# A change to a kernel

A Trainium2 kernel in raw Bass for eight cores. Each change is traced through the code before it is run; then its result is given, and at the end why.

## The reference

~~~python
import math
import jax, jax.numpy as jnp
from jax import lax
import numpy as np
D_MODEL = 1024
BATCH = 4
SEQ = 8192
DEPTH = 1
D_A = D_MODEL
D_B = D_MODEL
CONV_A_WIDTH = 3
CONV_B_WIDTH = 31
D_FF = 4 * D_MODEL
N_GROUPS = 16
LN_EPS = 1e-5
ALPHA = (2.0 * DEPTH) ** 0.25
BETA = (8.0 * DEPTH) ** -0.25
W_IN_COLS = 3 * D_A + 2 * D_B + 2 * D_MODEL
kernel_name = "hybrid_shortconv_conformer_gated_deepnorm"
def layernorm(x, gamma, beta):
    xf = x.astype(jnp.float32)
    mu = jnp.mean(xf, axis=-1, keepdims=True)
    var = jnp.mean(jnp.square(xf - mu), axis=-1, keepdims=True)
    y = (xf - mu) * lax.rsqrt(var + LN_EPS)
    y = y * gamma.astype(jnp.float32) + beta.astype(jnp.float32)
    return y.astype(x.dtype)
def causal_depthwise_conv(x, w):
    k = w.shape[0]
    c = x.shape[-1]
    return lax.conv_general_dilated(
        x, w[:, None, :].astype(x.dtype),
        window_strides=(1,),
        padding=[(k - 1, 0)],
        dimension_numbers=("NWC", "WIO", "NWC"),
        feature_group_count=c,
    )
def setup_inputs(seed: int = 0) -> dict:
    key = jax.random.key(seed)
    ks = jax.random.split(key, 20)
    f32 = jnp.float32
    nrm = lambda k, shape, scale: jax.random.normal(k, shape, f32) * scale
    return {
        "x": jax.random.normal(ks[0], (BATCH, SEQ, D_MODEL), f32),
        "w_in": nrm(ks[1], (D_MODEL, W_IN_COLS), D_MODEL ** -0.5),
        "conv_a_w": nrm(ks[2], (CONV_A_WIDTH, D_A), CONV_A_WIDTH ** -0.5),
        "w_out_a": nrm(ks[3], (D_A, D_MODEL), BETA * D_A ** -0.5),
        "conv_b_w": nrm(ks[4], (CONV_B_WIDTH, D_B), CONV_B_WIDTH ** -0.5),
        "conv_b_bias": nrm(ks[5], (D_B,), 0.02),
        "ln_b_gamma": 1.0 + nrm(ks[6], (D_B,), 0.02),
        "ln_b_beta": nrm(ks[7], (D_B,), 0.02),
        "w_out_b": nrm(ks[8], (D_B, D_MODEL), BETA * D_B ** -0.5),
        "w_o": nrm(ks[9], (D_MODEL, D_MODEL), BETA * D_MODEL ** -0.5),
        "ln1_gamma": 1.0 + nrm(ks[10], (D_MODEL,), 0.02),
        "ln1_beta": nrm(ks[11], (D_MODEL,), 0.02),
        "w_up": nrm(ks[12], (D_MODEL, D_FF), D_MODEL ** -0.5),
        "w_down": nrm(ks[13], (D_FF, D_MODEL), BETA * D_FF ** -0.5),
        "ln2_gamma": 1.0 + nrm(ks[14], (D_MODEL,), 0.02),
        "ln2_beta": nrm(ks[15], (D_MODEL,), 0.02),
    }
def token_mixer(x, w_in, conv_a_w, w_out_a, conv_b_w, conv_b_bias,
                ln_b_gamma, ln_b_beta, w_out_b, w_o):
    p = jnp.einsum("bsd,dc->bsc", x, w_in)
    splits = np.cumsum([D_A, D_A, D_A, D_B, D_B, D_MODEL])
    b_a, c_a, v_a, val_b, gate_b, g_a, g_b = jnp.split(p, splits, axis=-1)
    y_a = b_a * causal_depthwise_conv(c_a * v_a, conv_a_w)
    y_a = jnp.einsum("bsc,cd->bsd", y_a, w_out_a)
    u = val_b * jax.nn.sigmoid(gate_b)
    u = causal_depthwise_conv(u, conv_b_w) + conv_b_bias.astype(u.dtype)
    u = jax.nn.silu(layernorm(u, ln_b_gamma, ln_b_beta))
    y_b = jnp.einsum("bsc,cd->bsd", u, w_out_b)
    merged = jax.nn.sigmoid(g_a) * y_a + jax.nn.sigmoid(g_b) * y_b
    return jnp.einsum("bsd,de->bse", merged, w_o)
def channel_mixer(x, w_up, w_down):
    h = jnp.square(jax.nn.relu(jnp.einsum("bsd,df->bsf", x, w_up)))
    return jnp.einsum("bsf,fd->bsd", h, w_down)
def reference(x, w_in, conv_a_w, w_out_a, conv_b_w, conv_b_bias, ln_b_gamma,
              ln_b_beta, w_out_b, w_o, ln1_gamma, ln1_beta, w_up, w_down,
              ln2_gamma, ln2_beta):
    alpha = jnp.asarray(ALPHA, dtype=x.dtype)
    for _ in range(DEPTH):
        mix = token_mixer(x, w_in, conv_a_w, w_out_a, conv_b_w, conv_b_bias,
                          ln_b_gamma, ln_b_beta, w_out_b, w_o)
        x = layernorm(alpha * x + mix, ln1_gamma, ln1_beta)
        ff = channel_mixer(x, w_up, w_down)
        x = layernorm(alpha * x + ff, ln2_gamma, ln2_beta)
    return x
~~~

## The kernel

This version passes the check below. Parts that the changes do not touch are left out, as marked.

~~~python
from contextlib import ExitStack
import numpy as np
import concourse.bass as bass
import concourse.mybir as mybir
from concourse.bass_utils import run_bass_kernel_spmd
F32 = mybir.dt.float32
BF16 = mybir.dt.bfloat16
AF = mybir.ActivationFunctionType
ALU = mybir.AluOpType
D = 1024
SEQ = 8192
BATCH = 4
NCORES = 8
TOK = 4096
T = 512
NPASS = TOK // T
HL = 32
KB = 31
KA = 3
KS = 8
KE = 6
KD = KB - 4 * KE
NUN = 3
HY = 2
RW = T + 4 * KS - 4
NW = T + KD - 1
NREP = 2
NTT = 3
ALPHA = float(2.0 ** 0.25)
EPS = 1e-5
NS = 4
WPAD = 64
NMAIN = 8
B0, S30, WO0, A0, UP0, DN0 = 0, 4, 12, 14, 20, 28
NBLK = 36
class Sched:
    def __init__(self, nc, stack):
        self.nc = nc
        self.stack = stack
        self.sems = []
        self.streams = {k: [] for k in ("pe", "act", "dve", "pool", "sp")}
        self.eng_sem = {k: self.new_sem("e_" + k) for k in self.streams}
        self.eng_cnt = {k: 0 for k in self.streams}
        self.waited = {k: {} for k in self.streams}
        self.dma_cnt = {}
        self.buf_w = {}
        self.buf_r = {}
    def new_sem(self, name):
        h = self.stack.enter_context(self.nc.semaphore(name))
        self.sems.append(h)
        return len(self.sems) - 1
    def _waits(self, eng, reads, writes):
        deps = {}
        def add(tok):
            k, v = tok
            if eng == "pe" and k == self.eng_sem["pe"]:
                return
            if deps.get(k, 0) < v:
                deps[k] = v
# ... lines 60 to 74 left out
    def _commit(self, tok, reads, writes):
        for b in reads:
            d = self.buf_r.setdefault(b, {})
            if d.get(tok[0], 0) < tok[1]:
                d[tok[0]] = tok[1]
        for b in writes:
            self.buf_w[b] = tok
            self.buf_r[b] = {}
    def op(self, eng, fn, reads=(), writes=()):
        waits = self._waits(eng, reads, writes)
        self.eng_cnt[eng] += 1
        tok = (self.eng_sem[eng], self.eng_cnt[eng])
        self.streams[eng].append((waits, fn, (tok[0], 1)))
        self._commit(tok, reads, writes)
    def dma(self, eng, semkey, out, in_, reads=(), writes=()):
        waits = self._waits(eng, reads, writes)
        self.dma_cnt[semkey] = self.dma_cnt.get(semkey, 0) + 16
        tok = (semkey, self.dma_cnt[semkey])
        self.streams[eng].append(
            (waits, (lambda e, o=out, i=in_: e.dma_start(out=o, in_=i)), (semkey, 16)))
        self._commit(tok, reads, writes)
    def dma_batch(self, eng, semkey, pairs, reads=(), writes=()):
        waits = self._waits(eng, reads, writes)
        for out, in_ in pairs:
            self.dma_cnt[semkey] = self.dma_cnt.get(semkey, 0) + 16
            self.streams[eng].append(
                (waits, (lambda e, o=out, i=in_: e.dma_start(out=o, in_=i)), (semkey, 16)))
            waits = []
        self._commit((semkey, self.dma_cnt[semkey]), reads, writes)
    def final_wait(self, eng, toks):
        self.streams[eng].append((list(toks), None, None))
    def emit(self, eng, e):
        for waits, fn, inc in self.streams[eng]:
            for k, v in waits:
                e.wait_ge(self.sems[k], v)
            if fn is None:
                continue
            ins = fn(e)
            if inc is not None:
                ins.then_inc(self.sems[inc[0]], inc[1])
def build_nc():
    nc = bass.Bass("TRN2", target_bir_lowering=False)
    xblk = nc.dram_tensor("xblk", [NPASS, 128, 8, T], F32, kind="ExternalInput").ap()
    xh = nc.dram_tensor("xh", [128, 8, HL], F32, kind="ExternalInput").ap()
    wblk = nc.dram_tensor("wblk", [NBLK, 128, 4096], F32, kind="ExternalInput").ap()
    cwb_d = nc.dram_tensor("cwb", [128, 8, 4 * KS], F32, kind="ExternalInput").ap()
    ident4_d = nc.dram_tensor("ident4", [128, 32], F32, kind="ExternalInput").ap()
    cwn_d = nc.dram_tensor("cwn", [128, 8, KD], F32, kind="ExternalInput").ap()
    cwa_d = nc.dram_tensor("cwa", [128, 8, KA], F32, kind="ExternalInput").ap()
    pv_d = nc.dram_tensor("pv", [128, 7, 8], F32, kind="ExternalInput").ap()
    u0d = nc.dram_tensor("u0d", [8, 128, HL + TOK], BF16).ap()
    yblk = nc.dram_tensor("yblk", [NPASS, 128, 8, T], F32, kind="ExternalOutput").ap()
    wbf = nc.dram_tensor("wbf", [NBLK, 128, 4096 + WPAD], BF16).ap()[:, :, 0:4096]
    with ExitStack() as st:
        def sb(name, shape, dt):
            return st.enter_context(nc.sbuf_tensor(name, shape, dt))
        xbf = [sb(f"xbf{i}", [128, 8, T], BF16) for i in range(2)]
        xhbf = sb("xhbf", [128, 8, HL], BF16)
        tA = [sb(f"tA{i}", [128, T], F32) for i in range(4)]
        sgt = [sb(f"sgt{i}", [128, T], F32) for i in range(2)]
        cvb = [sb(f"cvb{i}", [128, T + 2], BF16) for i in range(2)]
        cvh = sb("cvh", [128, 8, 2], BF16)
        cwrep = sb("cwrep", [128, 8, 4 * KS, 32], BF16)
        rep = [sb(f"rep{i}", [128, 4, RW], BF16) for i in range(NREP)]
        apre = sb("apre", [128, 8, T], BF16)
        u = sb("u", [128, 8, T], F32)
        sq = [sb(f"sq{i}", [128, T], F32) for i in range(2)]
        sumS = [sb(f"sumS{i}", [128, T], F32) for i in range(2)]
        sumQ = [sb(f"sumQ{i}", [128, T], F32) for i in range(2)]
        sbf = [sb(f"sbf{i}", [128, T], BF16) for i in range(2)]
        mu = [sb(f"mu{i}", [128, T], F32) for i in range(2)]
        rstd = [sb(f"rstd{i}", [128, T], F32) for i in range(2)]
        tt = [sb(f"tt{i}", [128, T], F32) for i in range(NTT)]
        bx = sb("bx", [128, 8, T], BF16)
        res = sb("res", [128, 8, T], F32)
        h = sb("h", [128, 32, T], BF16)
        xft = [sb(f"xft{i}", [128, T], F32) for i in range(4)]
        wsl = [sb(f"wsl{i}", [128, 4096], BF16) for i in range(NS)]
        cwn = sb("cwn_s", [128, 8, KD], F32)
        un = [sb(f"un{i}", [128, NW], BF16) for i in range(NUN)]
        cwa = sb("cwa_s", [128, 8, KA], F32)
        pv = sb("pv_s", [128, 7, 8], F32)
        ones = sb("ones", [128, 128], BF16)
        ps = [st.enter_context(nc.psum_tensor(f"ps{i}", [128, T], F32)) for i in range(8)]
        ident4 = xft[0][:, 0:32]
        hsm = [xft[1][:, HL * i:HL * i + HL] for i in range(2)]
        u0h = [cvb[1][:, HL * i:HL * i + HL] for i in range(8)]
        ust = [(apre[:, k, :], ("apre", k)) for k in range(8)]
        for k in range(16):
            o = (k % 2) * (T // 2)
            ust.append((res[:, k // 2, o:o + T // 2].bitcast(BF16), ("ust", k)))
        cwb = sq[1][:, 0:8 * 4 * KS].rearrange("p (j k) -> p j k", k=4 * KS)
        S = Sched(nc, st)
        wsem = [S.new_sem(f"w{i}") for i in range(NS)]
        wcsem = [S.new_sem(f"wc{i}") for i in range(NS)]
        castsem = [S.new_sem(f"c{i}") for i in range(NBLK)]
        xbsem = [S.new_sem(f"xb{i}") for i in range(2)]
        xhsem = S.new_sem("xh")
        xfsem = [S.new_sem(f"xf{i}") for i in range(8)]
# ... lines 174 to 176 left out
        unsem = [S.new_sem(f"un{i}") for i in range(NUN)]
        repsem = [S.new_sem(f"rp{i}") for i in range(NREP)]
        udsem = [[S.new_sem(f"ud{p}_{i}") for i in range(8)] for p in range(2)]
        uhsem = [S.new_sem(f"uh{i}") for i in range(8)]
# ... lines 181 to 183 left out
        LATE = 4
# ... lines 185 to 200 left out
        BG = {b: 0 for b in list(range(A0, A0 + 6)) + list(range(S30, S30 + 4))}
        BG.update({UP0 + k: 1 for k in range(4)})
        BG.update({DN0 + k: 2 for k in range(6)})
        STORE = {b: 0 for b in range(S30 + 4, A0)}
        STORE.update({b: 1 for b in range(UP0 + 4, UP0 + 7)})
        STORE.update({b: 2 for b in (UP0 + 7, DN0 + 6, DN0 + 7)})
        def convert(*blks):
            for blk in blks:
                S.dma("pool", castsem[blk], wbf[blk], wblk[blk], writes=[("wbf", blk)])
        def w_load(L):
            blk, s = seq[L], L % NS
            if occ[L] < BG[blk] if blk in BG else occ[L] <= STORE[blk]:
                S.dma("pool", wcsem[s], wsl[s][:], wblk[blk], writes=[("wsl", s)])
            else:
                S.dma("sp", wsem[s], wsl[s][:], wbf[blk],
                      reads=[("wbf", blk)], writes=[("wsl", s)])
        def w_next(expect):
            n = wstate["use"]
            assert seq[n] == expect, (n, seq[n], expect)
            wstate["use"] += 1
            lim = min(n + NS - 1, len(seq) - 1)
            while wstate["next_load"] <= lim:
                w_load(wstate["next_load"])
                wstate["next_load"] += 1
            if expect in STORE and occ[n] == STORE[expect]:
                S.dma("sp", castsem[expect], wbf[expect], wsl[n % NS][:],
                      reads=[("wsl", n % NS)],
                      writes=[("wbf", expect)])
            return n % NS
        rot = {}
        def rt(name, n):
            v = rot.get(name, 0)
            rot[name] = (v + 1) % n
            return v
        held = set()
        busy = set()
        bank_state = {"n": 0}
        def nb():
            for _ in range(NMAIN):
                b = bank_state["n"]
                bank_state["n"] = (b + 1) % NMAIN
                if b not in held and b not in busy:
                    busy.add(b)
                    return b
            raise RuntimeError("no free PSUM bank")
        def rel(*bs):
            for b in bs:
                busy.discard(b)
        def mm(bank_ap, pairs, reads, writes, start=True, stop=True):
            def fn(e, pairs=pairs, bank_ap=bank_ap, start=start, stop=stop):
                last = None
                n = len(pairs)
                for idx, (l, r) in enumerate(pairs):
                    last = e.matmul(bank_ap, lhsT=l, rhs=r,
                                    start=(start and idx == 0), stop=(stop and idx == n - 1))
                return last
            S.op("pe", fn, reads=reads, writes=writes)
        def act(out, in_, func, reads, writes, bias=0.0, scale=1.0):
            S.op("act", lambda e: e.activation(out=out, in_=in_, func=func, bias=bias, scale=scale),
                 reads=reads, writes=writes)
        def tten(eng, out, in0, in1, op, reads, writes):
            S.op(eng, lambda e: e.tensor_tensor(out=out, in0=in0, in1=in1, op=op),
                 reads=reads, writes=writes)
        def tsc(eng, out, in0, s1, s2, op0, op1, reads, writes):
            if s2 is None:
                S.op(eng, lambda e: e.tensor_scalar(out=out, in0=in0, scalar1=s1, scalar2=None, op0=op0),
                     reads=reads, writes=writes)
            else:
                S.op(eng, lambda e: e.tensor_scalar(out=out, in0=in0, scalar1=s1, scalar2=s2,
                                                    op0=op0, op1=op1),
                     reads=reads, writes=writes)
        def stt(out, in0, scalar, in1, op0, op1, reads, writes):
            S.op("dve", lambda e: e.scalar_tensor_tensor(out=out, in0=in0, scalar=scalar, in1=in1,
                                                         op0=op0, op1=op1),
                 reads=reads, writes=writes)
        def copy(eng, out, in_, reads, writes):
            S.op(eng, lambda e: e.tensor_copy(out=out, in_=in_), reads=reads, writes=writes)
        def wk(s, kc, q):
            return wsl[s][:, kc * 512 + q * 128: kc * 512 + (q + 1) * 128]
        hB = [h[:, 8 * m:8 * m + 8, :].rearrange("p a n -> p (a n)") for m in range(4)]
        def hk(m):
            return [("h", f) for f in range(8 * m, 8 * m + 8)]
        def wB(j, kc, which):
            o = kc * 512 + ((j % 2) * 2 + which) * 128
            return hB[j // 2][:, o:o + 128]
        def F_gate(i, j, bv, bgk):
            r = rt("sgt", 2)
            act(sgt[r][:], ps[bgk][:, :], AF.Tanh, reads=[("ps", bgk)], writes=[("sgt", r)], scale=0.5)
            ub, uid = ust[rt("ust", 24)]
            stt(ub, sgt[r][:], 1.0, ps[bv][:, :], ALU.add, ALU.mult,
                reads=[("ps", bv), ("sgt", r)], writes=[uid])
            rel(bv, bgk)
            S.dma("sp", udsem[i % 2][j], u0d[j, :, HL + i * T:HL + (i + 1) * T], ub,
                  reads=[uid], writes=[("u0d", i % 2, j)])
        def F_mm(i, j, bv, bgk):
            for which, b in ((0, bv), (1, bgk)):
                mm(ps[b][:, :], [(wB(j, kc, which), xbf[i % 2][:, kc, :]) for kc in range(8)],
                   reads=hk(j // 2) + [("xbf", i % 2)], writes=[("ps", b)])
# ... lines 299 to 311 left out
        FO = (2, 3, 4, 5, 6, 7, 0, 1)
        def stage_F(k, each=None):
            i = FO[k]
            js = range(8)
            if k == 0:
                js = range(2, 8)
                bks = [(nb(), nb()) for _ in range(2)]
                for j in range(2):
                    for which, b in enumerate(bks[j]):
                        mm(ps[b][:, :], [(wB(j, kc, which), xbf[i % 2][:, kc, :]) for kc in range(4)],
                           reads=["w0a", "x0a"], writes=[("ps", b)], start=True, stop=False)
                for j in range(2):
                    for which, b in enumerate(bks[j]):
                        mm(ps[b][:, :], [(wB(j, kc, which), xbf[i % 2][:, kc, :]) for kc in range(4, 8)],
                           reads=hk(0) + [("xbf", i % 2)], writes=[("ps", b)], start=False, stop=True)
                    F_gate(i, j, *bks[j])
            for j in js:
                bv, bgk = nb(), nb()
                F_mm(i, j, bv, bgk)
                F_gate(i, j, bv, bgk)
                if i == 0:
                    F_halo(j)
                if each is not None:
                    each(j)
        def spread(i, j):
            r = (8 * i + j) % NREP
            src = u0d[j].rearrange("(g c) n -> c g n", c=32)
            c0 = i * T + 1
            S.dma_batch("sp", repsem[r],
                        [(rep[r][32 * t:32 * t + 32, :, :], src[:, :, c0 + t:c0 + t + RW])
                         for t in range(4)],
                        reads=[("u0d", i % 2, j)] + ([("u0dh", j)] if i == 0 else []),
                        writes=[("rep", r)])
            if i >= HY:
                r = (8 * i + j) % NUN
                c0 = i * T + HL + 1 - KB
                S.dma("sp", unsem[r], un[r][:], u0d[j, :, c0:c0 + NW],
                      reads=[("u0d", i % 2, j)], writes=[("un", r)])
        def add(out, in0, in1, reads, writes):
            tten("dve", out, in0, in1, ALU.add, reads=reads, writes=writes)
        def bf16_sum(src, reads):
            r = rt("sbf", 2)
            add(sbf[r][:], src[0], src[1], reads=reads, writes=[("sbf", r)])
            return r
        class Stats:
            def __init__(self, k):
                self.k = k
                self.first = None
            def take(self, n, val, valid, sqv, sqid, eng="dve"):
                k = self.k
                if n == 0:
                    self.first = (val, valid, sqv, sqid)
                elif n == 1:
                    v0, i0, s0, q0 = self.first
                    tten(eng, sumQ[k][:], s0, sqv, ALU.add, reads=[q0, sqid], writes=[("sumQ", k)])
                    add(sumS[k][:], v0, val, reads=[i0, valid], writes=[("sumS", k)])
                elif n < 7:
                    tten(eng, sumQ[k][:], sumQ[k][:], sqv, ALU.add, reads=[("sumQ", k), sqid],
                         writes=[("sumQ", k)])
                    add(sumS[k][:], sumS[k][:], val, reads=[("sumS", k), valid], writes=[("sumS", k)])
                else:
                    self.rs = bf16_sum((sumS[k][:], val), [("sumS", k), valid])
                    self.rq = bf16_sum((sumQ[k][:], sqv), [("sumQ", k), sqid])
            def finish(self, li):
                bm, be = nb(), nb()
                for r, b in ((self.rs, bm), (self.rq, be)):
                    mm(ps[b][:, :], [(ones[:, :], sbf[r][:])], reads=[("sbf", r), "ones"],
                       writes=[("ps", b)])
                ln_finalize(bm, be, li)
                rel(bm, be)
        def conv(i, j, st_):
            r = (8 * i + j) % NREP
            b = nb()
            k0 = 0 if i < HY else KS - KE
            def fn(e, r=r, b=b, j=j, k0=k0):
                last = None
                for k in range(k0, KS):
                    for g in range(4):
                        last = e.matmul(ps[b][32 * g:32 * g + 32, :],
                                        lhsT=cwrep[:, j, g * KS + k, :],
                                        rhs=rep[r][:, g, 4 * k:4 * k + T],
                                        start=(k == k0), stop=(k == KS - 1),
                                        tile_position=(0, 32 * g))
                return last
            S.op("pe", fn, reads=[("rep", r), "cwrep"], writes=[("ps", b)])
            act(u[:, j, :], ps[b][:, :], AF.Identity, reads=[("ps", b), "cst"], writes=[("u", j)],
                bias=pv[:, 0, j:j + 1])
            if i < HY:
                q = rt("sq", 2)
                act(sq[q][:], ps[b][:, :], AF.Square, reads=[("ps", b), "cst"], writes=[("sq", q)],
                    bias=pv[:, 0, j:j + 1])
            rel(b)
            if j + NREP < 8:
                spread(i, j + NREP)
            elif i < NPASS - 1:
                spread(i + 1, j + NREP - 8)
            if i < HY:
                st_.take(j, u[:, j, :], ("u", j), sq[q][:], ("sq", q))
        def conv_taps(i, j, lo, hi):
            r = (8 * i + j) % NUN
            for k in range(lo, hi):
                stt(u[:, j, :], un[r][:, k:k + T], cwn[:, j, k:k + 1], u[:, j, :], ALU.mult, ALU.add,
                    reads=[("un", r), ("u", j), "cwn"], writes=[("u", j)])
        def conv_sums(i, j, st_):
            q = rt("sq", 2)
            act(sq[q][:], u[:, j, :], AF.Square, reads=[("u", j)], writes=[("sq", q)])
            st_.take(j, u[:, j, :], ("u", j), sq[q][:], ("sq", q))
        def ln_finalize(bm, be, li):
            act(mu[li][:], ps[bm][:, :], AF.Copy, reads=[("ps", bm)], writes=[("mu", li)])
            act(rstd[li][:], ps[bm][:, :], AF.Square, reads=[("ps", bm)], writes=[("rstd", li)])
            stt(rstd[li][:], ps[be][:, :], EPS, rstd[li][:], ALU.add, ALU.subtract,
                reads=[("ps", be), ("rstd", li)], writes=[("rstd", li)])
            act(rstd[li][:], rstd[li][:], AF.Ln, reads=[("rstd", li)], writes=[("rstd", li)])
            act(rstd[li][:], rstd[li][:], AF.Exp, reads=[("rstd", li)], writes=[("rstd", li)], scale=-0.5)
        def ln_center(eng, src, srcid, li):
            r = rt("tt", NTT)
            tten(eng, tt[r][:], src, mu[li][:], ALU.subtract,
                 reads=[srcid, ("mu", li)], writes=[("tt", r)])
            tten(eng, tt[r][:], tt[r][:], rstd[li][:], ALU.mult,
                 reads=[("tt", r), ("rstd", li)], writes=[("tt", r)])
            return r
        def lnc_apply(j, eng="pool"):
            r = ln_center(eng, u[:, j, :], ("u", j), 0)
            def fin():
                act(bx[:, j, :], tt[r][:], AF.Silu, reads=[("tt", r), "cst"], writes=[("bx", j)],
                    bias=pv[:, 2, j:j + 1], scale=pv[:, 1, j:j + 1])
            return fin
        def ln1_apply(R, e_, eng="pool", late=False):
            buf, bid = R
            r = ln_center(eng, buf[:, e_, :], (bid, e_), 0)
            def fin():
                act(bx[:, e_, :], tt[r][:], AF.Identity, reads=[("tt", r), "cst"], writes=[("bx", e_)],
                    bias=pv[:, 4, e_:e_ + 1], scale=pv[:, 3, e_:e_ + 1])
                if late:
                    tsc("dve", buf[:, e_, :], tt[r][:], pv[:, 3, e_:e_ + 1], pv[:, 4, e_:e_ + 1],
                        ALU.mult, ALU.add, reads=[("tt", r), "cst"], writes=[(bid, e_)])
                else:
                    act(buf[:, e_, :], tt[r][:], AF.Identity, reads=[("tt", r), "cst"], writes=[(bid, e_)],
                        bias=pv[:, 4, e_:e_ + 1], scale=pv[:, 3, e_:e_ + 1])
            return fin
        def ln2_apply(i, R, e_, eng="pool"):
            buf, bid = R
            r = ln_center(eng, buf[:, e_, :], (bid, e_), 1)
            def fin():
                act(buf[:, e_, :], tt[r][:], AF.Identity, reads=[("tt", r), "cst"], writes=[(bid, e_)],
                    bias=pv[:, 6, e_:e_ + 1], scale=pv[:, 5, e_:e_ + 1])
                S.dma("act", osem[e_], yblk[i, :, e_, :], buf[:, e_, :],
                      reads=[(bid, e_)], writes=[("y", i, e_)])
            return fin
        ln_fin = []
        def ln_flush(keep=0):
            while len(ln_fin) > keep:
                ln_fin.pop(0)()
        def stage_S1A(i, first, j):
            xb = xbf[i % 2]
            ra = rt("tA", 4)
            rc = rt("cvb", 2)
            c = cvb[rc]
            cid = ("cvb", rc)
            h0 = None
            for w3 in range(3):
# ... lines 473 to 475 left out
                s = stage_S1A.s
                b = nb()
                mm(ps[b][:, :], [(wk(s, kc, q % 4), xb[:, kc, :]) for kc in range(8)],
                   reads=[("wsl", s), ("xbf", i % 2)], writes=[("ps", b)])
                b2 = None
                if first and w3 < 2:
                    b2 = nb()
                    mm(ps[b2][:, 0:HL], [(wk(s, kc, q % 4), xhbf[:, kc, :]) for kc in range(8)],
                       reads=[("wsl", s), "xhbf"], writes=[("ps", b2)])
                if w3 == 0:
                    act(tA[ra][:], ps[b][:, :], AF.Copy, reads=[("ps", b)], writes=[("tA", ra)])
                    rel(b)
                    if first:
                        h0 = rt("hsm", 2)
                        act(hsm[h0], ps[b2][:, 0:HL], AF.Copy, reads=[("ps", b2)], writes=[("hsm", h0)])
                        rel(b2)
                elif w3 == 1:
                    if first:
                        tten("dve", cvh[:, j, :], ps[b2][:, HL - 2:HL], hsm[h0][:, HL - 2:HL], ALU.mult,
                             reads=[("ps", b2), ("hsm", h0)], writes=[("cvh", j)])
                        rel(b2)
                    copy("dve", c[:, 0:2], cvh[:, j, :], reads=[("cvh", j)], writes=[cid])
                    tten("dve", c[:, 2:2 + T], ps[b][:, :], tA[ra][:], ALU.mult,
                         reads=[("ps", b), ("tA", ra)], writes=[cid])
                    rel(b)
                    copy("dve", cvh[:, j, :], c[:, T:T + 2], reads=[cid], writes=[("cvh", j)])
                else:
                    rk = rt("sgt", 2)
                    kid = ("sgt", rk)
                    tsc("dve", sgt[rk][:], c[:, 0:T], cwa[:, j, 0:1], None, ALU.mult, None,
                        reads=[cid, "cst"], writes=[kid])
                    for k in range(1, KA):
                        stt(sgt[rk][:], c[:, k:k + T], cwa[:, j, k:k + 1], sgt[rk][:], ALU.mult, ALU.add,
                            reads=[cid, kid, "cst"], writes=[kid])
                    tten("dve", apre[:, j, :], ps[b][:, :], sgt[rk][:], ALU.mult,
                         reads=[("ps", b), kid], writes=[("apre", j)])
                    rel(b)
        def stage_S3(i, M, each):
            xb = xbf[i % 2]
            mbuf, mid = M
            for j in range(8):
                s = w_next(S30 + j)
                rr = []
                for half, (rhs_t, rid) in enumerate(((apre, "apre"), (bx, "bx"))):
                    bgte, by = nb(), nb()
                    mm(ps[bgte][:, :], [(wk(s, kc, 2 * half), xb[:, kc, :]) for kc in range(8)],
                       reads=[("wsl", s), ("xbf", i % 2)], writes=[("ps", bgte)])
                    r = rt("tA", 4)
                    rr.append(r)
                    act(tA[r][:], ps[bgte][:, :], AF.Sigmoid, reads=[("ps", bgte)], writes=[("tA", r)])
                    rel(bgte)
                    mm(ps[by][:, :], [(wk(s, kc, 2 * half + 1), rhs_t[:, kc, :]) for kc in range(8)],
                       reads=[("wsl", s)] + [(rid, kc) for kc in range(8)], writes=[("ps", by)])
                    tten("dve", tA[r][:], ps[by][:, :], tA[r][:], ALU.mult,
                         reads=[("ps", by), ("tA", r)], writes=[("tA", r)])
                    rel(by)
                add(mbuf[:, j, :], tA[rr[0]][:], tA[rr[1]][:],
                    reads=[("tA", rr[0]), ("tA", rr[1])], writes=[(mid, j)])
                each(j)
        xap = [apre[:, 4 + 2 * k:6 + 2 * k, :].rearrange("p a n -> p (a n)").bitcast(F32) for k in range(2)]
        xfb = [t[:] for t in xft + sgt] + xap
        xfid = [[("xft", k)] for k in range(4)] + [[("sgt", k)] for k in range(2)]
        xfid += [[("apre", 4), ("apre", 5)], [("apre", 6), ("apre", 7)]]
        def xload(i, e_):
            S.dma("pool" if e_ < 6 else "act", xfsem[e_], xfb[e_], xblk[i, :, e_, :], reads=[],
                  writes=xfid[e_] + ({0: ["ident4"], 1: [("hsm", 0), ("hsm", 1)]}.get(e_, []) if i == 0 else []))
        def stage_mix(i, M, R, st_):
            mbuf, mid = M
            rbuf, rid = R
            s = w_next(WO0)
            pre = {}
            for e_ in range(3):
                pre[e_] = nb()
                mm(ps[pre[e_]][:, :], [(wk(s, kc, e_), mbuf[:, kc, :]) for kc in range(7)],
                   reads=[("wsl", s)] + [(mid, kc) for kc in range(7)], writes=[("ps", pre[e_])],
                   start=True, stop=False)
            prev = None
            for e_ in range(8):
                if e_ == 4:
                    s = w_next(WO0 + 1)
                if e_ in pre:
                    b = pre[e_]
                    mm(ps[b][:, :], [(wk(s, 7, e_ % 4), mbuf[:, 7, :])],
                       reads=[("wsl", s), (mid, 7)], writes=[("ps", b)], start=False, stop=True)
                else:
                    b = nb()
                    mm(ps[b][:, :], [(wk(s, kc, e_ % 4), mbuf[:, kc, :]) for kc in range(8)],
                       reads=[("wsl", s)] + [(mid, kc) for kc in range(8)], writes=[("ps", b)])
# ... lines 564 to 573 left out
        def stage_up(each):
            s = w_next(UP0)
            pre = {}
            for f in range(3):
                pre[f] = nb()
                mm(ps[pre[f]][:, :], [(wk(s, kc, f), bx[:, kc, :]) for kc in range(7)],
                   reads=[("wsl", s)] + [("bx", kc) for kc in range(7)], writes=[("ps", pre[f])],
                   start=True, stop=False)
            for f in range(32):
                if f % 4 == 0 and f > 0:
                    s = w_next(UP0 + f // 4)
                if f in pre:
                    b = pre[f]
                    mm(ps[b][:, :], [(wk(s, 7, f % 4), bx[:, 7, :])],
                       reads=[("wsl", s), ("bx", 7)], writes=[("ps", b)], start=False, stop=True)
                else:
                    b = nb()
                    mm(ps[b][:, :], [(wk(s, kc, f % 4), bx[:, kc, :]) for kc in range(8)],
                       reads=[("wsl", s)] + [("bx", kc) for kc in range(8)], writes=[("ps", b)])
                r = rt("tA", 4)
                act(tA[r][:], ps[b][:, :], AF.Relu, reads=[("ps", b)], writes=[("tA", r)])
                rel(b)
                act(h[:, f, :], tA[r][:], AF.Square, reads=[("tA", r)], writes=[("h", f)])
                each(f)
        def down_part(es, R, st_, each=None):
            rbuf, rid = R
            for e_ in es:
                s = w_next(DN0 + e_)
                b = nb()
                dpairs = [(wsl[s][:, kc * 128:(kc + 1) * 128], h[:, kc, :]) for kc in range(32)]
                if e_ == 0:
                    mm(ps[b][:, :], dpairs[:26], reads=[("wsl", s)] + [("h", kc) for kc in range(26)],
                       writes=[("ps", b)], start=True, stop=False)
                    mm(ps[b][:, :], dpairs[26:], reads=[("wsl", s)] + [("h", kc) for kc in range(26, 32)],
                       writes=[("ps", b)], start=False, stop=True)
                else:
                    mm(ps[b][:, :], dpairs, reads=[("wsl", s)] + [("h", kc) for kc in range(32)],
                       writes=[("ps", b)])
                stt(rbuf[:, e_, :], rbuf[:, e_, :], ALPHA, ps[b][:, :], ALU.mult, ALU.add,
                    reads=[(rid, e_), ("ps", b)], writes=[(rid, e_)])
                rel(b)
                q = rt("sq", 2)
                act(sq[q][:], rbuf[:, e_, :], AF.Square, reads=[(rid, e_)], writes=[("sq", q)])
                st_.take(e_, rbuf[:, e_, :], (rid, e_), sq[q][:], ("sq", q))
                if each is not None:
                    each(e_)
        def down_halves(i, R):
            rbuf, rid = R
            H = T // 2
            col = (slice(0, H), slice(H, T))
            m_, r_, k = mu[1], rstd[1], 1
            def chunk(e_, hf):
                c = col[hf]
                uid = ("uh", e_, hf)
                s = w_next(DN0 + e_)
                b = nb()
                mm(ps[b][:, 0:H], [(wsl[s][:, kc * 128:(kc + 1) * 128], h[:, kc, c]) for kc in range(32)],
                   reads=[("wsl", s)] + [("h", kc) for kc in range(32)], writes=[("ps", b)])
                stt(rbuf[:, e_, c], rbuf[:, e_, c], ALPHA, ps[b][:, 0:H], ALU.mult, ALU.add,
                    reads=[(rid, e_), uid, ("ps", b)], writes=[uid])
                rel(b)
                q = rt("sq", 2)
                act(sq[q][:, 0:H], rbuf[:, e_, c], AF.Square, reads=[uid], writes=[("sq", q)])
                if e_ == 0:
                    chunk.first = q
                elif e_ == 1:
                    add(sumS[k][:, c], rbuf[:, 0, c], rbuf[:, 1, c], reads=[("uh", 0, hf), uid],
                        writes=[("sumS", k)])
                    add(sumQ[k][:, c], sq[chunk.first][:, 0:H], sq[q][:, 0:H],
                        reads=[("sq", chunk.first), ("sq", q)], writes=[("sumQ", k)])
                elif e_ < 7:
                    add(sumS[k][:, c], sumS[k][:, c], rbuf[:, e_, c], reads=[("sumS", k), uid],
                        writes=[("sumS", k)])
                    add(sumQ[k][:, c], sumQ[k][:, c], sq[q][:, 0:H], reads=[("sumQ", k), ("sq", q)],
                        writes=[("sumQ", k)])
                else:
                    add(sbf[0][:, c], sumS[k][:, c], rbuf[:, e_, c], reads=[("sumS", k), uid],
                        writes=[("sbf", 0)])
                    add(sbf[1][:, c], sumQ[k][:, c], sq[q][:, 0:H], reads=[("sumQ", k), ("sq", q)],
                        writes=[("sbf", 1)])
            def finish(hf):
                c = col[hf]
                bm, be = nb(), nb()
                for r, b in ((0, bm), (1, be)):
                    mm(ps[b][:, 0:H], [(ones[:, :], sbf[r][:, c])], reads=[("sbf", r), "ones"],
                       writes=[("ps", b)])
                mid, rid_ = ("mu", 1, hf), ("rstd", 1, hf)
                act(m_[:, c], ps[bm][:, 0:H], AF.Copy, reads=[("ps", bm), ("mu", 1)], writes=[mid])
                act(r_[:, c], ps[bm][:, 0:H], AF.Square, reads=[("ps", bm), ("rstd", 1)], writes=[rid_])
                stt(r_[:, c], ps[be][:, 0:H], EPS, r_[:, c], ALU.add, ALU.subtract,
                    reads=[("ps", be), rid_], writes=[rid_])
                act(r_[:, c], r_[:, c], AF.Ln, reads=[rid_], writes=[rid_])
                act(r_[:, c], r_[:, c], AF.Exp, reads=[rid_], writes=[rid_], scale=-0.5)
                rel(bm, be)
            def sub(e_, hf, eng):
                c = col[hf]
                tten(eng, rbuf[:, e_, c], rbuf[:, e_, c], m_[:, c], ALU.subtract,
                     reads=[("uh", e_, hf), ("mu", 1, hf)], writes=[("uh", e_, hf)])
            def scale(e_, hf, eng):
                c = col[hf]
                uid = ("uh", e_, hf)
                tten(eng, rbuf[:, e_, c], rbuf[:, e_, c], r_[:, c], ALU.mult,
                     reads=[uid, ("rstd", 1, hf)], writes=[uid])
            def out(e_, hf):
                c = col[hf]
                uid = ("uh", e_, hf)
                act(rbuf[:, e_, c], rbuf[:, e_, c], AF.Identity, reads=[uid, "cst"], writes=[uid],
                    bias=pv[:, 6, e_:e_ + 1], scale=pv[:, 5, e_:e_ + 1])
                S.dma("sp", lsem[e_], yblk[i, :, e_, c], rbuf[:, e_, c],
                      reads=[uid], writes=[("y", i, e_, hf)])
# ... lines 684 to 710 left out
        def x_load(i):
            S.dma("pool", xbsem[i % 2], xbf[i % 2][:], xblk[i], writes=[("xbf", i % 2)])
        x_load(3)
        S.dma("pool", xhsem, xhbf[:], xh, writes=["xhbf"])
        S.dma("sp", csem[1], cwa[:], cwa_d, writes=["cst"])
        S.op("dve", lambda e: e.tensor_scalar(out=cwb, in0=cwb, scalar1=0.5, scalar2=None, op0=ALU.mult),
             reads=[("sq", 1)], writes=[("sq", 1)])
        S.dma("sp", csem[2], pv[:], pv_d, writes=["cst"])
        S.dma("sp", csem[5], cwn[:], cwn_d, writes=["cwn"])
        tsc("dve", cwn[:], cwn[:], 0.5, None, ALU.mult, None, reads=["cwn"], writes=["cwn"])
        for j in range(8):
            tten("dve", cwrep[:, j, :, :],
                 xft[0][:, None, 0:32].to_broadcast([128, 4 * KS, 32]),
                 cwb[:, j, :, None].to_broadcast([128, 4 * KS, 32]), ALU.mult,
                 reads=["ident4", ("sq", 1)], writes=["cwrep"])
        S.op("pool", lambda e: e.memset(ones[:], 1.0 / D), writes=["ones"])
        def take(tasks, n):
            for _ in range(n):
                if tasks:
                    ln_flush(1)
                    ln_fin.append(tasks.pop(0)())
        stC = Stats(0)
        stD = Stats(1)
        RES = (res, "res")
        MER = (h, "h")
        convert(A0)
        for k in range(8):
            def f0_each(j, k=k):
                if k == 6:
                    if j in (1, 2):
                        spread(0, j - 1)
                    if j in (5, 7):
                        conv(0, (j - 5) // 2, stC)
                elif k == 7:
                    if j % 2 == 1:
                        conv(0, 2 + j // 2, stC)
            stage_F(k, f0_each)
            if k + 2 < 8:
                x_load(FO[k + 2])
                convert(*((A0 + 1, A0 + 2), (A0 + 3, A0 + 4), (A0 + 5, S30), (S30 + 1,),
                          (S30 + 2,), (S30 + 3,))[k])
            if k == 6:
                for L in range(3):
                    w_load(L)
                wstate["next_load"] = 3
        lnc_tasks = [(lambda j=j: lnc_apply(j)) for j in range(8)]
        for j in range(8):
            stage_S1A(0, True, j)
            if j < 2:
                conv(0, 6 + j, stC)
            elif j == 2:
                stC.finish(0)
            else:
# ... lines 764 to 766 left out
        for i in range(NPASS):
            last = i == NPASS - 1
            for e_ in range(6):
                xload(i, e_)
            def s3_each(j, i=i, last=last):
                if i + 1 < HY:
                    if j in (1, 3, 5):
# ... lines 774 to 791 left out
            M = (xbf[(i + 1) % 2], "mer") if last else MER
            R = (u, "u") if last else RES
# ... lines 794 to 800 left out
            if not last:
                ln1_tasks = [(lambda e_=e_, R=R: ln1_apply(R, e_)) for e_ in range(8)]
                for j in range(8):
# ... lines 804 to 806 left out
                    else:
                        take(ln1_tasks, 2 if j < 3 else 1)
                    if i in (1, 2) and j in (1, 4):
                        convert((UP0 if i == 1 else DN0) + 2 + j // 4)
                    if j == 6 and i + 2 < NPASS:
                        x_load(i + 2)
                    if i + 1 < HY and j in (2, 5):
                        conv(i + 1, 3 + j // 4, stC)
                take(ln1_tasks, 8)
                ln_flush()
            else:
                def late_each(e_, stM=stM, R=R):
                    if e_ == 8 - LATE:
                        stM.finish(0)
                        for k in range(8):
                            take([lambda k=k: ln1_apply(R, k, "pool" if k % 3 == 2 else "dve", True)], 1)
                        ln_flush()
                down_part(range(8 - LATE, 8), RES, stD, late_each)
                ln2_tasks = [(lambda e_=e_: ln2_apply(NPASS - 2, RES, e_)) for e_ in range(8)]
            def up_each(f, i=i, last=last):
                if i == 2 and f in (4, 16):
                    convert(DN0 + 4 + f // 16)
                if i + 1 < HY:
                    if f in (8, 16, 24):
                        conv(i + 1, 4 + f // 8, stC)
                elif not last:
                    if f % 5 == 4 and f > 4 or f == 31:
                        conv_sums(i + 1, 7 if f == 31 else 1 + f // 5, stC)
                    if f % 5 == 0 and f < 30:
                        conv(i + 1, 2 + f // 5, stC)
                        conv_taps(i + 1, 2 + f // 5, 0, KD)
                if last and f == 1:
                    stD.finish(1)
                if last and f % 4 == 3:
                    take(ln2_tasks, 1)
            stage_up(up_each)
            if last:
                ln_flush()
                down_halves(i, R)
            else:
                lnc_tasks = [(lambda j=j: lnc_apply(j)) for j in range(8)]
                def d_each(e_, i=i):
                    if e_ == 0:
                        stC.finish(0)
                    elif i < NPASS:
                        take(lnc_tasks, 3 if i == NPASS - 2 else 2)
                    if e_ == 5:
                        ln_flush()
                if i < NPASS - 2:
                    down_part(range(8), RES, stD, d_each)
                    ln2_tasks = [(lambda e_=e_, i=i: ln2_apply(i, RES, e_)) for e_ in range(8)]
# ... lines 858 to 864 left out
            def _(e):
                S.emit("pe", e)
            @block.scalar
            def _(e):
                S.emit("act", e)
            @block.vector
            def _(e):
                S.emit("dve", e)
            @block.gpsimd
            def _(e):
                S.emit("pool", e)
            @block.sync
            def _(e):
                S.emit("sp", e)
# ... lines 879 to 881 left out
    def kblock(cols_src):
        return cols_src.reshape(8, 128, 512).transpose(1, 0, 2).reshape(128, 4096)
    cA, cC, cV, cVal, cGate, cGa, cGb = [k * D for k in range(7)]
    oB, oC, oV, oVal, oGate, oGa, oGb = cA, cC, cV, cVal, cGate, cGa, cGb
    def col(off, j):
        return w_in[:, off + j * 128: off + (j + 1) * 128]
# ... lines 888 to 904 left out
    for e_ in range(8):
# ... lines 906 to 908 left out
_NC_CACHE = {}
def kernel(x, w_in, conv_a_w, w_out_a, conv_b_w, conv_b_bias, ln_b_gamma, ln_b_beta,
# ... lines 911 to 921 left out
    pv = np.ascontiguousarray(np.stack([f(v).reshape(8, 128).T for v in vecs], axis=1))
    in_maps = []
    for c in range(NCORES):
        b, half = c // 2, c % 2
        t0 = half * TOK
        xs = x[b, t0:t0 + TOK, :]
        xb = np.ascontiguousarray(xs.reshape(NPASS, T, 8, 128).transpose(0, 3, 2, 1))
# ... lines 929 to 932 left out
        in_maps.append({"xblk": xb, "xh": xh, "wblk": wblk, "cwb": cwb, "cwn": cwn, "cwa": cwa, "pv": pv,
                        "ident4": np.tile(np.eye(32, dtype=np.float32), (4, 1))})
# ... lines 935 to 940 left out
        b, half = c // 2, c % 2
# ... lines 942 to 945 left out
~~~

## The check

Each version is built for the chip and then run in the instruction-level simulator with its race detector on. The run must end, and the outputs must be finite and agree with the reference within bounds. A version can fail by a data race, a semaphore race, a deadlock, NaN or inf, wrong values, a read of memory that it has not written, or a refusal by the build. The simulator fills memory that was never written with NaN and refuses most reads of bytes that still belong to an earlier tile.

## Change 1, to the kernel above

~~~diff
--- before.py
+++ after.py
@@ -21,11 +21,10 @@
 KE = 6
 KD = KB - 4 * KE
 NUN = 3
-HY = 2
+HY = 4
 RW = T + 4 * KS - 4
 NW = T + KD - 1
-NREP = 2
-NTT = 3
+NREP = 3
 ALPHA = float(2.0 ** 0.25)
 EPS = 1e-5
 NS = 4
@@ -144,7 +143,6 @@
         sbf = [sb(f"sbf{i}", [128, T], BF16) for i in range(2)]
         mu = [sb(f"mu{i}", [128, T], F32) for i in range(2)]
         rstd = [sb(f"rstd{i}", [128, T], F32) for i in range(2)]
-        tt = [sb(f"tt{i}", [128, T], F32) for i in range(NTT)]
         bx = sb("bx", [128, 8, T], BF16)
         res = sb("res", [128, 8, T], F32)
         h = sb("h", [128, 32, T], BF16)
@@ -342,6 +340,7 @@
                          for t in range(4)],
                         reads=[("u0d", i % 2, j)] + ([("u0dh", j)] if i == 0 else []),
                         writes=[("rep", r)])
+        def un_load(i, j):
             if i >= HY:
                 r = (8 * i + j) % NUN
                 c0 = i * T + HL + 1 - KB
@@ -405,6 +404,10 @@
                 spread(i, j + NREP)
             elif i < NPASS - 1:
                 spread(i + 1, j + NREP - 8)
+            if j + 2 < 8:
+                un_load(i, j + 2)
+            elif i < NPASS - 1:
+                un_load(i + 1, j - 6)
             if i < HY:
                 st_.take(j, u[:, j, :], ("u", j), sq[q][:], ("sq", q))
         def conv_taps(i, j, lo, hi):
@@ -423,37 +426,36 @@
                 reads=[("ps", be), ("rstd", li)], writes=[("rstd", li)])
             act(rstd[li][:], rstd[li][:], AF.Ln, reads=[("rstd", li)], writes=[("rstd", li)])
             act(rstd[li][:], rstd[li][:], AF.Exp, reads=[("rstd", li)], writes=[("rstd", li)], scale=-0.5)
-        def ln_center(eng, src, srcid, li):
-            r = rt("tt", NTT)
-            tten(eng, tt[r][:], src, mu[li][:], ALU.subtract,
-                 reads=[srcid, ("mu", li)], writes=[("tt", r)])
-            tten(eng, tt[r][:], tt[r][:], rstd[li][:], ALU.mult,
-                 reads=[("tt", r), ("rstd", li)], writes=[("tt", r)])
-            return r
+        def ln_center(eng, buf, bid, e_, li):
+            v = buf[:, e_, :]
+            tten(eng, v, v, mu[li][:], ALU.subtract,
+                 reads=[(bid, e_), ("mu", li)], writes=[(bid, e_)])
+            tten(eng, v, v, rstd[li][:], ALU.mult,
+                 reads=[(bid, e_), ("rstd", li)], writes=[(bid, e_)])
         def lnc_apply(j, eng="pool"):
-            r = ln_center(eng, u[:, j, :], ("u", j), 0)
+            ln_center(eng, u, "u", j, 0)
             def fin():
-                act(bx[:, j, :], tt[r][:], AF.Silu, reads=[("tt", r), "cst"], writes=[("bx", j)],
+                act(bx[:, j, :], u[:, j, :], AF.Silu, reads=[("u", j), "cst"], writes=[("bx", j)],
                     bias=pv[:, 2, j:j + 1], scale=pv[:, 1, j:j + 1])
             return fin
         def ln1_apply(R, e_, eng="pool", late=False):
             buf, bid = R
-            r = ln_center(eng, buf[:, e_, :], (bid, e_), 0)
+            ln_center(eng, buf, bid, e_, 0)
             def fin():
-                act(bx[:, e_, :], tt[r][:], AF.Identity, reads=[("tt", r), "cst"], writes=[("bx", e_)],
+                act(bx[:, e_, :], buf[:, e_, :], AF.Identity, reads=[(bid, e_), "cst"], writes=[("bx", e_)],
                     bias=pv[:, 4, e_:e_ + 1], scale=pv[:, 3, e_:e_ + 1])
                 if late:
-                    tsc("dve", buf[:, e_, :], tt[r][:], pv[:, 3, e_:e_ + 1], pv[:, 4, e_:e_ + 1],
-                        ALU.mult, ALU.add, reads=[("tt", r), "cst"], writes=[(bid, e_)])
+                    tsc("dve", buf[:, e_, :], buf[:, e_, :], pv[:, 3, e_:e_ + 1], pv[:, 4, e_:e_ + 1],
+                        ALU.mult, ALU.add, reads=[(bid, e_), "cst"], writes=[(bid, e_)])
                 else:
-                    act(buf[:, e_, :], tt[r][:], AF.Identity, reads=[("tt", r), "cst"], writes=[(bid, e_)],
+                    act(buf[:, e_, :], buf[:, e_, :], AF.Identity, reads=[(bid, e_), "cst"], writes=[(bid, e_)],
                         bias=pv[:, 4, e_:e_ + 1], scale=pv[:, 3, e_:e_ + 1])
             return fin
         def ln2_apply(i, R, e_, eng="pool"):
             buf, bid = R
-            r = ln_center(eng, buf[:, e_, :], (bid, e_), 1)
+            ln_center(eng, buf, bid, e_, 1)
             def fin():
-                act(buf[:, e_, :], tt[r][:], AF.Identity, reads=[("tt", r), "cst"], writes=[(bid, e_)],
+                act(buf[:, e_, :], buf[:, e_, :], AF.Identity, reads=[(bid, e_), "cst"], writes=[(bid, e_)],
                     bias=pv[:, 6, e_:e_ + 1], scale=pv[:, 5, e_:e_ + 1])
                 S.dma("act", osem[e_], yblk[i, :, e_, :], buf[:, e_, :],
                       reads=[(bid, e_)], writes=[("y", i, e_)])
@@ -516,19 +518,22 @@
             for j in range(8):
                 s = w_next(S30 + j)
                 rr = []
-                for half, (rhs_t, rid) in enumerate(((apre, "apre"), (bx, "bx"))):
-                    bgte, by = nb(), nb()
-                    mm(ps[bgte][:, :], [(wk(s, kc, 2 * half), xb[:, kc, :]) for kc in range(8)],
-                       reads=[("wsl", s), ("xbf", i % 2)], writes=[("ps", bgte)])
+                for half in range(2):
+                    b = nb()
+                    mm(ps[b][:, :], [(wk(s, kc, 2 * half), xb[:, kc, :]) for kc in range(8)],
+                       reads=[("wsl", s), ("xbf", i % 2)], writes=[("ps", b)])
                     r = rt("tA", 4)
                     rr.append(r)
-                    act(tA[r][:], ps[bgte][:, :], AF.Sigmoid, reads=[("ps", bgte)], writes=[("tA", r)])
-                    rel(bgte)
-                    mm(ps[by][:, :], [(wk(s, kc, 2 * half + 1), rhs_t[:, kc, :]) for kc in range(8)],
-                       reads=[("wsl", s)] + [(rid, kc) for kc in range(8)], writes=[("ps", by)])
-                    tten("dve", tA[r][:], ps[by][:, :], tA[r][:], ALU.mult,
-                         reads=[("ps", by), ("tA", r)], writes=[("tA", r)])
-                    rel(by)
+                    act(tA[r][:], ps[b][:, :], AF.Sigmoid, reads=[("ps", b)], writes=[("tA", r)])
+                    rel(b)
+                for half, (rhs_t, rid) in enumerate(((apre, "apre"), (bx, "bx"))):
+                    r = rr[half]
+                    b = nb()
+                    mm(ps[b][:, :], [(wk(s, kc, 2 * half + 1), rhs_t[:, kc, :]) for kc in range(8)],
+                       reads=[("wsl", s)] + [(rid, kc) for kc in range(8)], writes=[("ps", b)])
+                    tten("dve", tA[r][:], ps[b][:, :], tA[r][:], ALU.mult,
+                         reads=[("ps", b), ("tA", r)], writes=[("tA", r)])
+                    rel(b)
                 add(mbuf[:, j, :], tA[rr[0]][:], tA[rr[1]][:],
                     reads=[("tA", rr[0]), ("tA", rr[1])], writes=[(mid, j)])
                 each(j)
@@ -627,8 +632,10 @@
                 uid = ("uh", e_, hf)
                 s = w_next(DN0 + e_)
                 b = nb()
-                mm(ps[b][:, 0:H], [(wsl[s][:, kc * 128:(kc + 1) * 128], h[:, kc, c]) for kc in range(32)],
-                   reads=[("wsl", s)] + [("h", kc) for kc in range(32)], writes=[("ps", b)])
+                for lo, hi in (((0, 20), (20, 32)) if e_ == 0 else ((0, 32),)):
+                    mm(ps[b][:, 0:H], [(wsl[s][:, kc * 128:(kc + 1) * 128], h[:, kc, c]) for kc in range(lo, hi)],
+                       reads=[("wsl", s)] + [("h", kc) for kc in range(lo, hi)], writes=[("ps", b)],
+                       start=lo == 0, stop=hi == 32)
                 stt(rbuf[:, e_, c], rbuf[:, e_, c], ALPHA, ps[b][:, 0:H], ALU.mult, ALU.add,
                     reads=[(rid, e_), uid, ("ps", b)], writes=[uid])
                 rel(b)
@@ -737,7 +744,7 @@
         for k in range(8):
             def f0_each(j, k=k):
                 if k == 6:
-                    if j in (1, 2):
+                    if j in (1, 2, 3):
                         spread(0, j - 1)
                     if j in (5, 7):
                         conv(0, (j - 5) // 2, stC)
@@ -835,9 +842,9 @@
                     if f % 5 == 0 and f < 30:
                         conv(i + 1, 2 + f // 5, stC)
                         conv_taps(i + 1, 2 + f // 5, 0, KD)
-                if last and f == 1:
+                if last and f == 5:
                     stD.finish(1)
-                if last and f % 4 == 3:
+                if last and f > 6 and f % 3 == 1:
                     take(ln2_tasks, 1)
             stage_up(up_each)
             if last:
~~~

### Trace

1. The diff, hunk by hunk.
 - `HY` 2→4, `NREP` 2→3, `NTT` and the three `tt` tiles removed.
 - The `un` load leaves `spread` and becomes `un_load`, called from `conv` two blocks ahead; `spread` now runs three ahead.
 - `ln_center` works in place on `u`/`res`; `lnc_apply`, `ln1_apply` and `ln2_apply` follow.
 - `stage_S3` computes both gates first, then both products, one bank at a time.
 - `down_halves` splits the `e_ == 0` chain 20+12.
 - `f0_each` primes three spreads; the last pass moves `stD.finish(1)` to f==5 and takes tasks at f%3==1 above 6.

2. Space. `tt` frees 3*512*4 = 6144 bytes per partition. A third `rep` is 4*540*2 = 4320 bytes. The total falls. `repsem` gains one semaphore; the printed lists stay well below 256.

3. `rep` ring. `spread` and `conv` both use `(8 * i + j) % NREP`. Priming at k=6 gives spread(0,0), (0,1), (0,2) at j=1,2,3, into slots 0,1,2. conv(0,0) at j=5 reads slot 0, then issues spread(0,3) into slot 0. conv(0,2) at k=7, j=1 issues spread(0,5) into slot 2. conv(0,5) at k=7, j=7 reads slot 2 and issues spread(1,0): 8%3 = 2. conv(0,7) reads slot 1 and issues spread(1,2): 10%3 = 1. Block n+3 always takes the slot that n has just read, and the write tag `("rep", r)` waits for that conv's PE count. The last ones, conv(7,5..7), issue nothing.

4. Is `u0d` written before the earlier spreads? `each(j)` runs after `F_gate` and `F_halo(j)`, so spread(0,2) at j=3 follows the store of (0,2) and its halo call (partly left out). spread(0,3) at j=5 follows store j=3. spread(1,0), now issued at k=7, j=7, follows the i=1, j=0 store of the same stage. It also reads the tail of block 0: columns 513 to 543, while its tag names only parity 1. The same SP queue already executed the wait of spread(0,0) on `udsem[0][0]` at its final total of 64, so block 0 has landed. For later i both parities' totals were already waited for on SP. Each DMA wait is for a full total, which the Trainium skill gives as the only value meaning all data landed.

5. `un` ring with `HY = 4`. The first loads are un_load(4,0) from conv(3,6), slot 32%3 = 2, and un_load(4,1) from conv(3,7), slot 0. conv(4,0) issues (4,2) into slot 1. For a middle trip, conv(4,3) issues (4,5), slot 37%3 = 1, which was block (4,2), slot 34%3 = 1. Its taps come directly after its own conv at f==0 in `up_each`, before conv(4,3) at f==5. The distance of two is the old distance, so taps in the left-out part of `s3_each` see the same order. Columns run from i*T+2 to i*T+519, inside stored data. Every un_load(i,j) comes after spread(i,j) on SP, so the earlier waits cover its tail too.

6. Passes 1 and 2 now take the `i + 1 < HY` path. Convs 3,4 come in the ln1 loop at j=2,5, and 5,6,7 at f=8,16,24. `s3_each` prints the branch j in (1,3,5), with its body partly left out. `stC.take` therefore gets 5,6,7 last, and `stC.finish(0)` follows at e_==0. `k0 = 0` and 8 shifts of 4 residues cover the filter, as i=0 does in both versions. The first `sq` must survive until n==1: the printed users are stC, stM-like stats and down stages, none of them between two S3 trips. Whether `ln2_tasks` sits in a branch that `HY` turns off is not printed; it is not guessed at.

7. In-place `u` in `lnc_apply`. Question: can a later conv overwrite `u[j]` before the delayed `fin` is issued? `tt` used to protect this. In the steady state e_=1..4 take eight tasks and e_==5 flushes, before the next pass begins. At start-up and for pass 6, the flush lines are partly hidden, but `stage_S3` at j=0 reads all eight `("bx", kc)`, which the fins produce. With correct old values, all fins must be issued before that, and printed convs of the next pass come only after trip j=0 through `each`. For pass 7, `u` is next written by the mix, after S3. Closed. After issue, the Silu read carries `("u", j)`, so later writers wait for it.

8. In-place `res` and late `u`. The old `fin` also wrote `buf[:, e_, :]`, so it already had to be issued before any later writer. In ln1, bx is read from `buf` first, then `buf` is rewritten. In the late form ACT reads and DVE rewrites; the write tag `(bid, e_)` makes DVE wait for ACT. The stats read raw values before `finish`, and Pool's writes wait on those readers. Pool touches SBUF only.

9. Does `down_halves` overwrite `mu[1]` while Pool still reads it? It names `("mu", 1, hf)` as its write tag and only reads `("mu", 1)`, so no reader of the old mu is waited for by tag. The last Pool multiply of ln2 writes `("res", 7)`; the ACT fin flushed after `stage_up` waits for that count, and the counts cover the earlier subtracts. ACT itself later writes `mu` and `rstd`. Closed. Similarly the `("uh", ..)` writer on DVE follows DVE's own late `tsc`, which waited for ACT's bx read.

10. Last-pass timing. f=7,10,...,31 with f%3==1 gives nine slots for eight tasks, the eighth at f=28; `ln_flush()` then issues the rest. `finish` at f==5 precedes f=7, and banks of `pre` 0..2 are already released, so `nb()` finds two.

11. `stage_S3`: `rr` holds two of four `tA` slots, and nothing printed takes another between gate and product. Every bank is written, read and released in issue order, with `("ps", b)` ordering reuse. Weight quarters 0,2 for gates and 1,3 for products are unchanged. Later reads of `apre` still precede `each(j)`.

12. Split chain: first part `start=True`, kc 0..19; second `start=False`, kc 20..31, `stop=True`. Same bank and columns, no other start in between; by the Trainium skill's PSUM page the second part accumulates on set bits. `fn` binds its pairs by default argument, so the loop variables are safe.

13. Deadlock. Every wait names a token already committed in program order, and each queue keeps that order, so the added SP DMAs close no cycle.

14. Weighing: no fault was found. The riskiest new access is the in-place centering of `u` with a delayed Silu; the S3 read of all `("bx", kc)` before the next convs closes it. The remaining doubt is the unseen branches around `HY`. The forecast is a pass.

Verdict before the run: it passes the check (chance of passing: 88 in 100).

### Result

The version passed the check. It also gave the right result on a Trainium2 chip.

## Why change 1 passed

A near version gave wrong values:

~~~text
output 0 (4, 8192, 1024): relative error 4.542e-02 (under 2e-2 is asked for); farthest at (3, 2220, 97): -0.03357067331671715 for -0.47548967599868774
~~~

From that version to this one:

~~~diff
--- before.py
+++ after.py
@@ -341,4 +341,5 @@
                         reads=[("u0d", i % 2, j)] + ([("u0dh", j)] if i == 0 else []),
                         writes=[("rep", r)])
+        def un_load(i, j):
             if i >= HY:
                 r = (8 * i + j) % NUN
@@ -404,4 +405,8 @@
             elif i < NPASS - 1:
                 spread(i + 1, j + NREP - 8)
+            if j + 2 < 8:
+                un_load(i, j + 2)
+            elif i < NPASS - 1:
+                un_load(i + 1, j - 6)
             if i < HY:
                 st_.take(j, u[:, j, :], ("u", j), sq[q][:], ("sq", q))
~~~

The place most easily broken is the `un` ring, which has `NUN = 3` slots while `NREP` grows to 3. `conv(i, j)` issues the look-ahead load before `conv_taps(i, j)` reads `un[r]`. The new `un_load(i, j + 2)` keeps the distance at two, so the load goes to the slot of block j-1. In the printed `up_each`, those taps are already issued, and the `("un", r)` tag makes the DMA wait for them.

The near version left the load inside `spread`, now called three ahead. `conv(4, 0)` would then load block (4, 3) into slot 35 % 3 = 2, the slot of (4, 0), 32 % 3 = 2. The taps of (4, 0), issued later, wait for that load through their tag and multiply another block's channels. Everything is ordered, so there is no race, only finite wrong values: `relative error 4.542e-02`.

The farthest point fits. Token 2220 lies in pass 4 (2048 to 2559), the first with `i >= HY`. Output channel 97 does not point to a conv block, because `w_out_b` and `w_o` mix all channels after the convolution. The deciding rule comes from the code: tags order accesses in issue order and do not know which block a slot should hold. The kernel before the change was protected by `NREP = 2` against `NUN = 3`.

The trace in hindsight. The forecast was right. Step 5 decided it: it ran the `un` slots by hand, found (4,5) and (4,2) both in slot 37 % 3 = 34 % 3 = 1, and set the taps of (4,2) before `conv(4, 3)`. It did not say that a distance of three would have overwritten the current block. Step 14 ranked the in-place centering as the riskiest access, while the near run points to the `un` ring. Steps 4, 5, 6 and 7 touch left-out lines: `F_halo`, the taps in `s3_each`, the `ln2_tasks` branch, and the start-up and pass-6 flush. Step 7 inferred the flush from the S3 reads. The pass leaves no visible fault there.

To carry over. When one ring's look-ahead is lengthened, check every other load issued by the same helper. If a load is issued before the current block's read, its distance must be less than its own ring's slot count, because dependency tags will order the overwrite without preventing it.
